# A change to a kernel

A Trainium2 kernel in raw Bass. Each change is traced through the code before it is run; then its result is given, and at the end why.

## The inputs

From the reference program:

~~~python
D_MODEL = 1024
BATCH = 1
SEQ = 512
DEPTH = 1
N_META = 16
CHUNK = 128
PAD = CHUNK - N_META
RET_HEADS = 4
RET_DK = D_MODEL // RET_HEADS
RET_DV = 2 * RET_DK
SB_HEADS = D_MODEL // 64
SB_DH = 64
D_FF = -(-8 * D_MODEL // (3 * 256)) * 256
ROPE_BASE = 10000.0
NORM_EPS = 1e-6
GN_EPS = 1e-5
PROJ_SPLIT = (
    RET_HEADS * RET_DK,
    RET_HEADS * RET_DK,
    RET_HEADS * RET_DV,
    RET_HEADS * RET_DV,
    SB_HEADS * SB_DH,
    SB_HEADS * SB_DH,
    SB_HEADS * SB_DH,
    D_MODEL,
    D_MODEL,
)
PROJ_WIDTH = sum(PROJ_SPLIT)
HEAD_DIM = 64
MIX_WIDTH = D_MODEL
W_A = MIX_WIDTH // 2
W_B = MIX_WIDTH - W_A
N_HEADS_A = W_A // HEAD_DIM
N_HEADS_B = W_B // HEAD_DIM
CONV_A_WIDTH = 3
CONV_B_WIDTH = 31
IN_PROJ_WIDTH = 3 * W_A + 2 * W_B
D_FF_2 = ((8 * D_MODEL // 3 + 255) // 256) * 256
RMS_EPS = 1e-6
LN_EPS = 1e-5
_drawn_inputs = setup_inputs
def setup_inputs(seed=0):
    out = dict(first_inputs(seed))
    for name, value in second_inputs(seed + 1).items():
        if name != "x":
            out[name + "_2"] = value
    return out
def setup_inputs(seed=0):
    import zlib
    import numpy as np
    out = dict(_drawn_inputs(seed))
    spreads = {}
    factors = {'norm_mix_post': 2.669,
     'norm_ffn_pre': 2.716,
     'norm_ffn_post': 12.965,
     'conv_b_bias_2': 43.416,
     'ln_b_gain_2': 155.24,
     'ln_b_bias_2': 200.0,
     'pre_mix_norm_2': 4.566,
     'post_mix_norm_2': 15.38,
     'pre_ffn_norm_2': 3.675,
     'post_ffn_norm_2': 17.784,
     'meta_tokens_2': 2.678}
    for name, (base, spread) in spreads.items():
        noise = np.random.default_rng([zlib.crc32(name.encode()), seed]).standard_normal(out[name].shape)
        drawn = base * np.exp(spread * noise) if base else spread * noise
        out[name] = __import__('jax').numpy.asarray(drawn.astype(out[name].dtype))
    for name, factor in factors.items():
        out[name] = (out[name] * factor).astype(out[name].dtype)
    return out
~~~

## The kernel

This version passes the check below. Parts that the changes do not touch are left out, as marked.

~~~python
from contextlib import ExitStack
import numpy as np
import concourse.bass as bass
from concourse import mybir
F32 = mybir.dt.float32
F32R = mybir.dt.float32r
ACT = mybir.ActivationFunctionType
ALU = mybir.AluOpType
P = 128
D = 1024
DT = D // P
SEQ = 512
# ... lines 13 to 116 left out
def added(u):
    return type(u) is int and ADDED[0] <= u < ADDED[1]
class Place:
# ... lines 120 to 132 left out
    def strip(self, j):
        return self.s0 + j - self.per_s * self.first + self.per_s * self.i
# ... lines 135 to 145 left out
    def before(self, j):
        return self.strip(j) + 1 - (FF_REACH[self.phase.removesuffix("_2"), j] if self.depth == 7 else self.depth)
class Steps:
    def __init__(self, sem, names):
        self.sem, self.names, self.n = sem, list(names), 0
        self.index = {x: k for k, x in enumerate(self.names)}
        assert len(self.index) == len(self.names)
    def at(self, name, i=0):
        return self.index[name] + 1 + len(self.names) * i
    def step(self, name):
        want = self.names[self.n % len(self.names)]
        assert name == want, (name, want)
        self.n += 1
        return self.sem, 1
def build(nc, units, xfm, meta2, consts, dec, vecs, out):
# ... lines 161 to 163 left out
    def sem(name):
        return ctx.enter_context(nc.semaphore(name))
# ... lines 166 to 189 left out
    Q_two = sb("Q_two", [P, 2, 2, SEQ], F32R, quad)
# ... lines 191 to 270 left out
    wx_lo = [sb(f"wx_lo{n}", [P, 3, UNIT // 4], F32R, ffns) for n in range(2)]
    up_in = sb("up_in", [P, 2, SEQ], F32, ffns)
    T3_raw = up_in[:, :, :].rearrange("p a (b c) -> p (a b) c", b=2)
    ffns.close()
    conv_sig = sb("conv_sig", [P, 2, FULL])
    glu = sb("glu", [P, CT, TAPS_B - 1 - META + FULL])
    glu_val = sb("glu_val", [P, 2, FULL])
    c_in = sb("c_in", [P, 2, FULL])
    u_in = sb("u_in", [P, 2, FULL])
    b_in = sb("b_in", [P, 2, SEQ])
    c_sum = u_in[:, :, 0:SEQ]
    z = sb("z", [P, CT, SEQ])
    y2_hi = sb("y2_hi", [P, DT, SEQ], F32R, align=512)
    y2_lo = sb("y2_lo", [P, DT, SEQ], F32R, align=512)
    consts_in = sem("consts_in")
    rot_in = sem("rot_in")
    cmat_ready = sem("cmat_ready")
    w_loaded = [sem("w_loaded0"), sem("w_loaded1")]
    w_hi_ready = sem("w_hi_ready")
    w_lo_ready = sem("w_lo_ready")
    w_neg_ready = sem("w_neg_ready")
    w_lo_added = [sem("w_lo_added0"), sem("w_lo_added1")]
    strip_done = sem("strip_done")
    strip_free = sem("strip_free")
    x_in = [sem(f"x_in{n}") for n in range(4)]
    vec_in = sem("vec_in")
    ones_ready = sem("ones_ready")
    x_loaded = sem("x_loaded")
    decay_loaded = sem("decay_loaded")
    memset_done = sem("memset_done")
    keys_padded = sem("keys_padded")
    stored = sem("stored")
    sq_done = sem("sq_done")
    sq_added = sem("sq_added")
    std_ready = sem("std_ready")
    norm_scaled = sem("norm_scaled")
    x_hi_ready = sem("x_hi_ready")
    x_lo_ready = sem("x_lo_ready")
    post_done = sem("post_done")
    half_done = sem("half_done")
    acc_half = sem("acc_half")
    sq_half = sem("sq_half")
    sq_half_added = sem("sq_half_added")
    sum_half = sem("sum_half")
    std_half = sem("std_half")
    scaled_half = sem("scaled_half")
    post_half = sem("post_half")
    x_hi_half = sem("x_hi_half")
    x_lo_half = sem("x_lo_half")
    sq_pre = sem("sq_pre")
    sum_pre = sem("sum_pre")
    std_pre = sem("std_pre")
    scaled_pre = sem("scaled_pre")
    x_hi_pre = sem("x_hi_pre")
    x_lo_pre = sem("x_lo_pre")
    km_ready = sem("km_ready")
    k_high = sem("k_high")
    k_twice = sem("k_twice")
    q_high = sem("q_high")
# ... lines 330 to 339 stand in the diff
    v_act = Steps(sem("v_act"), ["V_hi0", "VM_hi", "V_hi1"])
    v_dve = Steps(sem("v_dve"), ["V_lo0", "VM_lo"])
    hd_act = Steps(sem("hd_act"), ["abs1", "abs2", "abs0", "exp1", "exp0", "ln1", "ln0", "hi1", "hi0", "later_hi", "all_hi",
                                   "a_part1", "a_part2", "a_hi1", "a_part0", "a_hi0"])
    hd_dve = Steps(sem("hd_dve"), ["sp1", "sp2", "sp0", "sp_lo1", "later2", "later1", "sp_lo0", "later_lo", "all", "all_lo",
                                   "a_lo1", "a_lo0"])
    hd_pe = Steps(sem("hd_pe"), ["scores", "logs1", "logs0"])
    t_act = Steps(sem("t_act"), ["RQ_hi0", "RQ_hi1", "RK_hi0", "RK_hi1"])
    t_dve = Steps(sem("t_dve"), ["q_cos", "q_sin", "q_r1", "q_r2", "q_lo",
                                 "k_cos", "k_sin", "k_r1", "k_r2", "k_lo", "k_meta"])
    r_act = Steps(sem("r_act"), ["S_hi", "SM_hi", "V_hi0", "V_hi1", "V_hi2", "V_hi3", "VM_hi",
                                 "g_sig0", "g_sig1", "g_sig2", "g_sig3",
                                 "y_sq0", "y_sq1", "y_sq2", "y_sq3", "ln", "std",
                                 "z_hi0", "z_hi1", "z_hi2", "z_hi3"])
    r_dve = Steps(sem("r_dve"), ["S0", "S1", "S2", "S3", "SM", "S_lo", "SM_lo", "VM_lo",
                                 "y0", "y1", "y2", "y3", "ys1", "ys2", "ys3",
                                 "yc0", "yc1", "yc2", "yc3", "sqs1", "sqs2", "sqs3", "yg",
                                 "z0", "z1", "z_lo0", "z2", "z_lo1", "z3", "z_lo2", "z_lo3"])
    r_pe = Steps(sem("r_pe"), ["scores", "v_half", "v_meta", "y", "mean", "var"])
    premixed = sem("premixed")
    mixed = sem("mixed")
    quad_ready = sem("quad_ready")
    gate_used = sem("gate_used")
    logit_gate = sem("logit_gate")
    m_split_hi = sem("m_split_hi")
    m_split_lo = sem("m_split_lo")
    f_act = Steps(sem("f_act"), ["sig0", "sig1", "M_hi"])
    f_dve = Steps(sem("f_dve"), ["act0", "act1", "prod", "M_lo"])
    g_dve = Steps(sem("g_dve"), ["g1", "g0"])
    c7_pe = Steps(sem("c7_pe"), ["P6", "P7", "P5"])
    c7_act = Steps(sem("c7_act"), ["a"])
    c7_dve = Steps(sem("c7_dve"), ["u2", "u3", "c22"])
    t_sums = Steps(sem("t_sums"), ["b12", "t1", "t2", "t4", "t3", "t1_lo", "t2_lo", "t4_lo", "t3_lo"])
    t_high = Steps(sem("t_high"), ["t1_hi", "t2_hi", "t4_hi", "t3_hi"])
    wx_first = Steps(sem("wx_first"), ["s3", "s1"])
    wx_second = Steps(sem("wx_second"), ["s2", "s4"])
    wx_hi_ready = sem("wx_hi_ready")
    wx_lo_ready = sem("wx_lo_ready")
    eps_ready = sem("eps_ready")
    eps_added = sem("eps_added")
    acc_zero = sem("acc_zero")
    ret_zero = sem("ret_zero")
    c_act = Steps(sem("c_act"), ["y_hi0", "y_hi1", "y_hi2", "y_hi3", "zsq0", "zsq1", "zsq2", "zsq3", "ln", "std",
                                 "sig0", "lin0", "sig1", "lin1", "zhi0", "sig2", "lin2", "zhi1",
                                 "sig3", "lin3", "zhi2", "zhi3"])
    short = [f"ca{c}_{k}" for k in range(TAPS_A) for c in range(2)]
    c_dve = Steps(sem("c_dve"), ["pad", "glu0", "glu1", "glu2", "glu3", "u0", "u1"] + short + ["ya0", "ya1", "u2", "u3"]
                  + ["2nd" + x for x in short] + ["ya2", "ya3"]
                  + ["zp0", "zp1", "zc0", "zc1", "zc2", "zq0", "zc3", "zq1"]
                  + [f"{x}{t}" for x in ("zn", "yb") for t in range(CT)])
    c_pe = Steps(sem("c_pe"), [f"{x}{t}" for x in ("mean", "var") for t in range(2)])
    y2_ready = sem("y2_ready")
    conv_step = sem("conv_step")
    def place_of(u, ring):
        for phase in ("ffn0", "ffn0_2"):
            n = u - START[phase][0] if type(u) is int else -1
            if n in (0, 1):
                return first_hi[n], first_lo[n]
        return w_hi[ring][:, :], w_lo[ring][:, :]
# ... lines 399 to 439 left out
    def _(sync):
# ... lines 441 to 450 left out
        def load(u, slot, less):
            sync.wait_ge(w_hi_ready, u - 1)
            if type(u) is int and added(u - 2):
# ... lines 454 to 501 left out
    def _(pool):
# ... lines 503 to 522 left out
        for n in range(2):
# ... lines 524 to 530 left out
            def first_sums(at, j, idx):
# ... lines 532 to 534 left out
                if not (type(idx) is int and idx == 0):
# ... lines 536 to 553 left out
    def _(pe):
# ... lines 555 to 567 left out
        def take(at, s, after_wide=None):
            if after_wide is not None and after_wide < 3:
                pe.wait_ge(strip_free, at.strip(s) - (1, 2, 2)[after_wide])
            elif not (type(at.strip(s)) is int and at.strip(s) < at.depth):
                pe.wait_ge(strip_free, at.before(s))
        def unit(at, j, s, kind, width, x, cs=None, ready=None, after_wide=False, together=2):
# ... lines 574 to 576 left out
            cs = range(STRIPS[kind]) if cs is None else cs
            groups = [cs[:together]] + [[c] for c in cs[together:]] if ready else [[c] for c in cs]
            halves = [(0, HALF), (HALF, FULL)] if width == FULL else [(META, FULL)]
            for group in groups:
                for c in group:
                    take(at, s + c, c if after_wide else None)
                for k in range(tiles):
                    if ready and group is groups[0]:
# ... lines 585 to 661 left out
        def value_strip(at, j, s, half, meta):
# ... lines 663 to 667 left out
            for nb, col, x in parts:
                for k in range(DT):
                    end = half == 1 and x is parts[-1][2] and k == DT - 1
# ... lines 671 to 673 left out
            if half == 0:
                rows = meta.stop - meta.start
                for k in range(DT):
                    for y in w:
                        m = nc.tensor.matmul(psum[0:rows, at.bank(s) + 1, 0:256], XM[:, k, meta], y[:, k, :],
                                             start=k == 0 and y is w[0], stop=k == DT - 1 and y is w[1],
                                             skip_group_check=True)
                m.then_inc(strip_done, 1)
        def key_strip(at, j, s, ready=None, first=False):
            weights_ready(at, j)
            take(at, s)
            w = [ring3(r[at.ring(j)], "P") for r in (w_hi, w_lo)]
            for k in range(DT):
                if ready:
                    pe.wait_ge(*ready(k))
                last = k == DT - 1
                for n, (a, b) in enumerate(((0, HALF), (HALF, FULL))):
                    mm3(psum[:, at.bank(s) + n, 0:HALF], [y[:, k, 0:P] for y in w], from_x(k, a, b),
                        k == 0, last, (strip_done, 1) if last and n else None)
                if first:
                    mm3(psum[:, at.bank(s + 1), :], [y[:, k, P:2 * P] for y in w], from_x(k, META, FULL),
                        k == 0, last, (strip_done, 1) if last else None)
        def scores(t, r, at, s, g, p):
            if r:
                pe.wait_ge(strip_free, at.strip(s) + 1)
            else:
                pe.wait_ge(q_low, p + 1)
            pe.wait_ge(k_twice, 2 * p + r + 1)
            if not (type(g) is int and g == 0):
                pe.wait_ge(hd_act.sem, hd_act.at("a_part0", g - 1))
            for b in range(BLOCKS):
                dst = psum[:, 4 + KEY_BANK[b], KEY_COL[b]:KEY_COL[b] + KEY_LEN[b]]
                for n, keys in enumerate((K_hi, K_lo)):
                    nc.tensor.matmul(dst, keys[:, t, r, META + b * P:META + (b + 1) * P], Q_two[:, t, r, b * P:SEQ],
                                     start=b < 3 and n == 0, stop=False, skip_group_check=True)
                if b < 2:
                    nc.tensor.matmul(psum[:, 4 + b, 0:P], cmat[:, C_IDENT, :], cmat[:, C_BLOCKED, :],
                                     start=False, stop=False, skip_group_check=True)
            diagonals = psum[:, 6, :].rearrange("p (n c) -> p n c", c=P)[:, 0:3:2, :]
            m = nc.tensor.matmul(diagonals, cmat[:, C_IDENT, :], cmat[:, C_BLOCKED:C_BLOCKED + 2, :],
                                 start=False, stop=False, skip_group_check=True)
            m.then_inc(*hd_pe.step("scores"))
        def logs(g):
            def add_to(b, c0, which, hi, lo, cols):
                for x in (hi, lo):
                    m = nc.tensor.matmul(psum[:, 4 + b, c0:c0 + cols.stop - cols.start], cmat[:, which, :], x[:, cols],
                                         start=False, stop=False, skip_group_check=True)
                return m
            pe.wait_ge(hd_dve.sem, hd_dve.at("sp_lo1", g))
            add_to(1, 0, C_TRI, sp_hi, sp_lo, slice(KEY_OFF[1], KEY_OFF[2]))
            add_to(1, P, C_ALL, sp_hi, sp_lo, slice(KEY_OFF[2], KEY_OFF[3]))
            add_to(1, 2 * P, C_ALL, sp_hi, sp_lo, slice(KEY_OFF[3], PACKED))
            add_to(2, 0, C_TRI, sp_hi, sp_lo, slice(KEY_OFF[2], PACKED))
            add_to(2, P, C_ALL, sp_hi, sp_lo, slice(KEY_OFF[3], PACKED)).then_inc(*hd_pe.step("logs1"))
            pe.wait_ge(hd_dve.sem, hd_dve.at("sp_lo0", g))
            add_to(0, 0, C_TRI, sp_hi, sp_lo, slice(0, KEY_OFF[1]))
            pe.wait_ge(hd_dve.sem, hd_dve.at("later_lo", g))
            nc.tensor.matmul(psum[:, 4, P:SEQ], cmat[:, C_ALL, :], later_hi, start=False, stop=False, skip_group_check=True)
            nc.tensor.matmul(psum[:, 4, P:SEQ], cmat[:, C_ALL, :], later_lo, start=False, stop=False,
# ... lines 733 to 738 stand in the diff
                                         start=r == 0 and n == 0, stop=False, skip_group_check=True)
            m.then_inc(*mk_pe.step("m_scores"))
        def meta_logs(r, p, g):
            if r == 0:
                pe.wait_ge(mk_dve.sem, mk_dve.at("m_lo", p))
                for x in (m_hi, m_lo):
                    nc.tensor.matmul(psum[0:MROWS, 7, :], cmat[:, C_TRI_META, 0:MROWS], x[:, :], start=False,
                                     stop=False, skip_group_check=True)
            pe.wait_ge(hd_dve.sem, hd_dve.at("all_lo", g))
            for x in (sp_all_hi, sp_all_lo):
                m = nc.tensor.matmul(psum[0:MROWS, 7, :], cmat[:, C_ROWS, MROWS * r:MROWS * (r + 1)], x[:, :], start=False,
                                     stop=False, skip_group_check=True)
            if r == 1:
                m.then_inc(*mk_pe.step("m_rows"))
        def outputs(t, r, g, p):
            pe.wait_ge(hd_dve.sem, hd_dve.at("a_lo1", g))
            if r:
                pe.wait_ge(y_head, g)
            elif not (type(p) is int and p == 0):
                pe.wait_ge(y_out, p)
            for b in (1, 2, 3, 0):
                if b == 0:
                    pe.wait_ge(hd_dve.sem, hd_dve.at("a_lo0", g))
                cols = slice(KEY_OFF[b], KEY_OFF[b] + KEY_LEN[b])
                both = V_parts[:, 2 * b + t, r, :, :].rearrange("p n c -> p (n c)")
                nc.tensor.matmul(psum[:, 3, b * P:SEQ], both, a_hi[:, cols], start=b == 1, stop=False, skip_group_check=True)
                m = nc.tensor.matmul(psum[0:SB_DH, 3, b * P:SEQ], V_hi[:, 2 * b + t, r, :], a_lo[:, cols], start=False,
                                     stop=b == 0, skip_group_check=True)
            m.then_inc(head_out, 1)
        def meta_outputs(t, p):
# ... lines 769 to 775 stand in the diff
            for c in cs:
                if c != 2:
                    pe.wait_ge(strip_free, at.strip(4 + c) - (1 if c < 2 else 2))
                for k in range(2):
                    mm3(psum[:, QUAD_BANKS[c % 3], 0:SEQ], [x[:, k, c * P:(c + 1) * P] for x in w],
                        (Y_hi[:, k, :], Y_lo[:, k, :]), k == 0, k == 1, (strip_done, 1) if k else None)
        def quad_body(at, i, has_d, has_next):
            g, p = 4 * i, 2 * i
            dj, ds = 2, 4
            nj, ns = 3, 12 if has_d else 6
            value_strip(at, 0, 0, 0, slice(0, MROWS))
            if not has_d:
                meta_scores(0, 0)
            logs(g)
            value_strip(at, 0, 1, 1, None)
            meta_logs(0, p, g)
            scores(0, 1, at, -1, g + 1, p)
            pe.wait_ge(v_dve.sem, v_dve.at("VM_lo", i))
            pe.wait_ge(strip_free, at.strip(1) + 1)
            outputs(0, 0, g, p)
            key_strip(at, 1, 2)
            logs(g + 1)
            unit(at, 1, 2, "P", SEQ, from_x, [1])
# ... lines 799 to 806 stand in the diff
            else:
                unit(at, dj, ds, "P", SEQ, from_x, [0])
            logs(g + 2)
            if has_d:
                quad_strips(at, range(4, 8))
            else:
                unit(at, dj, ds, "P", SEQ, from_x, [1])
            meta_logs(0, p + 1, g + 2)
            scores(1, 1, at, 3, g + 3, p + 1)
            outputs(1, 0, g + 2, p + 1)
            if has_next:
                key_strip(at, nj, ns)
            else:
                unit(at, nj, ns, "P", SEQ, from_x, [0])
            logs(g + 3)
            unit(at, nj, ns, "P", SEQ, from_x, [1])
            meta_logs(1, p + 1, g + 3)
# ... lines 824 to 832 stand in the diff
        pe.wait_ge(cmat_ready, 1)
        pe.wait_ge(keys_padded, 2)
        scores(0, 0, at, 1, 0, 0)
        pe.wait_ge(quad_ready, 2)
        pe.wait_ge(keys_padded, 8)
        quad_body(Place("quad_first"), 0, False, True)
        with pe.Fori(1, QUADS - 1) as i:
            quad_body(Place("quads", i, 4, 14, first=1), i, True, True)
        quad_body(Place("quad_last"), QUADS - 1, True, False)
        at = Place("quad_end").four()
        pe.wait_ge(strip_free, at.strip(0))
        unit(at, 0, 0, "D", SEQ, seq_of(Y_hi, Y_lo), None, counted(y_lo_ready, 2 * QUADS - 2), False, 3)
        def gates(phase):
            at = Place(phase)
            for j in range(2):
                unit(at, j, 2 * j, "P", SEQ, from_x)
        def ret_values(at, n, i):
            weights_ready(at, n)
            w = [ring3(r[at.ring(n)], "R") for r in (w_hi, w_lo)]
            for b in range(BLOCKS):
                if n == 0 and b < 2:
                    take(at, b)
                x = split(X_hi, X_lo, ALL, ALL, slice(META + b * P, META + (b + 1) * P))
                for k in range(4):
                    end = n == 1 and k == 3
                    mm3(psum[:, b, :], (x[0][:, 4 * n + k], x[1][:, 4 * n + k]), (w[0][:, k, :], w[1][:, k, :]),
                        n == 0 and k == 0, end, (strip_done, 1) if end else None)
            if n == 0:
                pe.wait_ge(r_dve.sem, r_dve.at("SM", i))
            for k in range(4):
                for y in w:
                    m = nc.tensor.matmul(psum[0:2 * META, 7, :], XM[:, 4 * n + k, META:3 * META], y[:, k, :],
                                         start=n == 0 and k == 0 and y is w[0], stop=n == 1 and k == 3 and y is w[1],
                                         skip_group_check=True)
            m.then_inc(*r_pe.step("v_meta" if n else "v_half"))
        def ret_scores(i):
            pe.wait_ge(t_dve.sem, t_dve.at("k_meta", i))
            for b in range(BLOCKS):
                for t in range(2):
                    mm3(psum[:, 4 + KEY_BANK[b], KEY_COL[b]:KEY_COL[b] + KEY_LEN[b]],
                        split(RK_hi, RK_lo, ALL, t, slice(META + b * P, META + (b + 1) * P)),
                        split(RQ_hi, RQ_lo, ALL, t, slice(b * P, SEQ)), t == 0 and b < 3, t == 1)
            for t in range(2):
                mm3(psum[0:2 * META, 7, :],
                    split(RKM_hi, RKM_lo, ALL, t, ALL),
                    split(RQ_hi, RQ_lo, ALL, t, ALL), t == 0, t == 1,
                    r_pe.step("scores") if t else None)
        def mean():
            nc.tensor.matmul(psum[:, 4, :], ones[:, :], S_f[:, 0:SEQ], start=True, stop=True)\
                .then_inc(*r_pe.step("mean"))
        def var():
            nc.tensor.matmul(psum[:, 5, :], ones[:, :], S_f[:, 0:SEQ], start=True, stop=True)\
                .then_inc(*r_pe.step("var"))
        def head_body(at, i, has_next):
            for n in range(2):
                ret_values(at, n, i)
            for n in range(2):
                unit(at, 2 + n, 4 + 2 * n, "P", SEQ, from_x)
            pe.wait_ge(r_dve.sem, r_dve.at("VM_lo", i))
# ... lines 892 to 899 left out
            kw = FULL if has_next else SEQ
# ... lines 901 to 908 left out
            if has_next:
# ... lines 910 to 918 left out
        at = Place("head0")
# ... lines 920 to 926 left out
        def out_product(phase, x, n, ready=None):
# ... lines 928 to 931 left out
            for c in range(2):
                pe.wait_ge(strip_free, at.strip(2 + c) + 1)
# ... lines 934 to 1057 left out
        at = Place("conv_b")
# ... lines 1059 to 1078 left out
        at = Place("conv_a")
# ... lines 1080 to 1082 left out
        at = Place("w_out2_a").eight()
# ... lines 1084 to 1098 left out
        at = Place("w_out2_b").eight()
# ... lines 1100 to 1105 left out
        for c in range(4):
            pe.wait_ge(*((acc_half, Early(5).tile(6)) if c == 3 else (strip_free, at.strip((0, 2, 3)[c]) + 1)))
# ... lines 1108 to 1112 left out
    def _(act):
        def a(out_, in_, f, **kw):
            return nc.scalar.activation(out_, in_, f, **kw)
        def split_hi(at, j):
            act.wait_ge(w_loaded[at.ring(j)], 16 * (at.loads(j) + 1))
            u = at.unit(j)
            if type(u) is int and added(u + 2):
                a(w_lo[at.ring(j)][:, :], w_raw[at.ring(j)][:, :], ACT.Copy, scale=-1.0).then_inc(w_neg_ready, 1)
            a(place_of(at.unit(j) + 2, at.ring(j))[0], w_raw[at.ring(j)][:, :], ACT.Copy).then_inc(w_hi_ready, 1)
        def strips(at, s, n=1):
            act.wait_ge(strip_done, at.strip(s) + n)
        def norm(n, src, width, k_split=None, first=None):
# ... lines 1125 to 1138 left out
            if width == FULL:
                dst, ps = wide(std[:, :]), psum[:, 6:8, 0:HALF]
            else:
                dst, ps = std[:, 0:SEQ], psum[:, 6, :]
            if n:
                act.wait_ge(norm_scaled, scaled(n))
            eps = "no_eps" if n % 4 == 3 else "norm_eps"
            a(dst, ps, ACT.Ln, scale=1.0 / D, bias=g_col(eps, 0)).then_inc(std_ready, 1)
            act.wait_ge(std_ready, 2 * n + 1)
            a(dst, dst, ACT.Exp, scale=-0.5).then_inc(std_ready, 1)
            if n % 4 == 2:
                a(eps_v[:, :], ps, ACT.Identity, scale=NORM_EPS / P, bias=g_col("eps_v", 0)).then_inc(eps_ready, 1)
            if k_split is not None:
                for k in range(DT):
                    act.wait_ge(norm_scaled, scaled(n) + k + 1)
                    a(X_hi[:, k, 0:width] if width == FULL else X_hi[:, k, META:FULL],
                      normed[:, k % 2, 0:width], ACT.Copy).then_inc(x_hi_ready, 1)
        def squares(n, tile, width, ready, then=None):
            def src(k):
                ready(k)
                dst = sq[:, k % 2, 0:width]
                if k == 0 and n != 4:
                    dst = normed[:, 0, :] if n == 0 else sq_sum if n % 2 else h_sq[:, :]
                a(dst, tile(k), ACT.Square).then_inc(sq_done, 1)
                if then:
                    then(k)
            return src
        def use(functions):
            act.preload_act_table_set({"ln, exp": "natural_log_exp_and_others",
                                       "sigmoid": "sigmoid_and_others"}[functions])
        norm(0, squares(0, lambda k: h[:, k, :], FULL, lambda k: act.wait_ge(x_in[k // 2], 16)), FULL, 0)
        act.wait_ge(consts_in, 16)
        a(cmat[:, :, :].rearrange("p a b -> p (a b)"), acc[:, 0:2, :].rearrange("p a b -> p (a b)")[:, 0:N_CMAT * P],
          ACT.Copy).then_inc(cmat_ready, 1)
        H1, H0 = slice(SEQ, PACKED), slice(0, SEQ)
        def softplus(g):
            act.wait_ge(hd_pe.sem, hd_pe.at("scores", g))
            for n in (1, 2, 0):
                bank, off, w = PARTS[n]
                a(sp[:, off:off + w], psum[:, 4 + bank, 0:w], ACT.Abs).then_inc(*hd_act.step(f"abs{n}"))
            for n, cols, ready in ((1, H1, "abs2"), (0, H0, "abs0")):
                act.wait_ge(hd_act.sem, hd_act.at(ready, g))
                a(sp[:, cols], sp[:, cols], ACT.Exp, scale=-1.0).then_inc(*hd_act.step(f"exp{n}"))
            for n, cols in ((1, H1), (0, H0)):
                act.wait_ge(hd_act.sem, hd_act.at(f"exp{n}", g))
                a(sp[:, cols], sp[:, cols], ACT.Ln, bias=g_col("one", 0)).then_inc(*hd_act.step(f"ln{n}"))
            for n, cols, ready in ((1, H1, "sp2"), (0, H0, "sp0")):
                act.wait_ge(hd_dve.sem, hd_dve.at(ready, g))
                a(sp_hi[:, cols], sp[:, cols], ACT.Copy).then_inc(*hd_act.step(f"hi{n}"))
            act.wait_ge(hd_dve.sem, hd_dve.at("later1", g))
            a(later_hi, sp[:, SEQ:SEQ + LATER].rearrange("p (a b) -> p a b", a=DT), ACT.Copy).then_inc(*hd_act.step("later_hi"))
        def weights(g):
            act.wait_ge(hd_dve.sem, hd_dve.at("all", g))
            a(sp_all_hi[:, :], sp[:, 0:SEQ], ACT.Copy).then_inc(*hd_act.step("all_hi"))
            for half, cols, parts in ((1, H1, (1, 2)), (0, H0, (0,))):
                act.wait_ge(hd_pe.sem, hd_pe.at(f"logs{half}", g))
                for n in parts:
                    bank, off, w = PARTS[n]
                    a(a_f[:, off:off + w], psum[:, 4 + bank, 0:w], ACT.Exp).then_inc(*hd_act.step(f"a_part{n}"))
# ... lines 1198 to 1203 stand in the diff
            a(m_f[0:MROWS, :], m_f[0:MROWS, :], ACT.Exp, scale=-1.0).then_inc(*mk_act.step("m_exp"))
            act.wait_ge(mk_act.sem, mk_act.at("m_exp", p))
            a(m_f[0:MROWS, :], m_f[0:MROWS, :], ACT.Ln, bias=g_col("one", 0)[0:MROWS]).then_inc(*mk_act.step("m_ln"))
            act.wait_ge(mk_dve.sem, mk_dve.at("m_sp", p))
            a(m_hi[0:MROWS, :], m_f[0:MROWS, :], ACT.Copy).then_inc(*mk_act.step("m_hi"))
        def meta_weights(p):
            act.wait_ge(mk_pe.sem, mk_pe.at("m_rows", p))
            a(m_f[0:MROWS, :], psum[0:MROWS, 7, :], ACT.Exp).then_inc(*mk_act.step("am_exp"))
            act.wait_ge(mk_act.sem, mk_act.at("am_exp", p))
            a(m_hi[0:MROWS, :], m_f[0:MROWS, :], ACT.Copy).then_inc(*mk_act.step("am_hi"))
        def halves(r):
            return (slice(SB_DH * x, SB_DH * (x + 1)) for x in (r, 1 - r))
        def key_hi(t, at, s, r):
            own, other = halves(r)
            strips(at, s)
            a(wide(K_hi[own, t, r, :]), strip_view(at.bank(s), FULL)[own], ACT.Copy).then_inc(k_high, 1)
        def key_twice(t, r, p):
            own, other = halves(r)
            act.wait_ge(k_high, 2 * p + r + 1)
            a(K_hi[other, t, r, :], as_f32(K_hi[own, t, r, :]), ACT.Copy).then_inc(k_twice, 1)
        def query_hi(t, at, s, r):
            own, other = halves(r)
            strips(at, s)
            a(Q_two[own, t, r, :], psum[own, at.bank(s), :], ACT.Copy, scale=SB_DH ** -0.5).then_inc(q_high, 1)
        def value_hi(at, half):
            strips(at, half)
            a(V_hi[:, 4 * half:4 * half + 4, :, :],
              psum[:, at.bank(half), :].rearrange("p (a r c) -> p a r c", r=2, c=SB_DH), ACT.Copy)\
                .then_inc(*v_act.step(f"V_hi{half}"))
            if half == 0:
                act.wait_ge(strip_free, at.strip(0) + 1)
                a(VM_hi[0:MROWS, :, :], VM[0:MROWS, :, :], ACT.Copy).then_inc(*v_act.step("VM_hi"))
        def lower_rows(g):
            act.wait_ge(head_out, g + 1)
            if not (type(g) is int and g == 0):
                act.wait_ge(y_head, g)
            a(Y_low, psum[SB_DH:P, 3, :], ACT.Copy).then_inc(y_lower, 1)
        def y_hi(t, p):
            act.wait_ge(y_out, p + 1)
            a(Y_hi[:, t, :], Y[:, :], ACT.Copy).then_inc(y_hi_ready, 1)
        def quad_body(at, i, has_d, has_next):
            g, p = 4 * i, 2 * i
            nj, ns = 3, 12 if has_d else 6
            softplus(g)
            if not has_d:
                act.wait_ge(w_hi_ready, 2)
                split_hi(Place("quad_start"), 0)
            meta_softplus(p)
            if has_d:
                y_hi(1, p - 1)
            value_hi(at, 0)
            weights(g)
            value_hi(at, 1)
            split_hi(at, 0)
            softplus(g + 1)
            lower_rows(g)
            for r in range(2):
                key_hi(1, at, 2, r)
                key_twice(1, r, p + 1)
# ... lines 1263 to 1271 left out
            strips(at, ns - 1)
# ... lines 1273 to 1276 left out
            if has_next:
                for r in range(2):
                    key_hi(0, at, ns, r)
                    key_twice(0, r, p + 2)
            weights(g + 3)
            if has_next:
                for r in range(2):
                    query_hi(0, at, ns + 1, r)
            meta_weights(p + 1)
            lower_rows(g + 3)
            strips(at, ns + 1)
            split_hi(at, nj)
        at = Place("quad_start")
# ... lines 1290 to 1302 left out
        at = Place("quad_end")
# ... lines 1304 to 1326 left out
        def head_body(at, i, has_next):
# ... lines 1328 to 1347 left out
            if has_next:
                use("ln, exp")
            else:
                act.wait_ge(strip_free, at.strip(8))
# ... lines 1352 to 1358 left out
            if has_next:
# ... lines 1360 to 1374 left out
            if not has_next:
# ... lines 1376 to 1380 left out
            if has_next:
# ... lines 1382 to 1386 left out
        at = Place("head0")
# ... lines 1388 to 1395 left out
        at = Place("head_out")
# ... lines 1397 to 1401 left out
        def full_square(n, k, at):
            act.wait_ge(strip_free, at.strip(k) + 1)
# ... lines 1404 to 1406 left out
        def half_square(n, k, part, at):
            e, cols = Early(n), TOKENS[part]
            if part:
                act.wait_ge(strip_free, at.strip(k) + 1)
# ... lines 1411 to 1435 left out
        at = Place("w_out")
# ... lines 1437 to 1459 left out
        def ffn(tag, n):
            def sigmoids(at, s, i):
                for c in range(2):
                    act.wait_ge(strip_free, at.strip(s + c) + 1)
# ... lines 1464 to 1570 left out
        at = Place("ffn_end")
# ... lines 1572 to 1613 left out
        at = Place("conv_b")
        def take(at, s, n, f, dst, free=None):
# ... lines 1616 to 1630 left out
        at = Place("conv_a")
# ... lines 1632 to 1640 left out
        at = Place("w_out2_a").eight()
# ... lines 1642 to 1671 left out
        at = Place("w_out2_b")
# ... lines 1673 to 1700 left out
    def _(dve):
# ... lines 1702 to 1706 left out
        def strips(at, s, n=1):
            dve.wait_ge(strip_done, at.strip(s) + n)
# ... lines 1709 to 1772 left out
        def half_strip(n, at, k, part, copy=False):
# ... lines 1774 to 1826 left out
            add_squares(n + 1, DT - 2)
            if n == 5:
                split_lo(at, 0)
            split_lo(at, 1)
        for k in range(1, DT - 1):
            add_squares(0, k)
        first_hi_of(0)
        first_lo_of(0)
        dve.wait_ge(vec_in, 16)
        for n in range(4):
            dve.wait_ge(x_in[n], 16)
        norm_split(0, 0, FULL, "pre_mix")
        first_hi_of(1)
        dve.wait_ge(consts_in, 16)
        def softplus(g, first=None, between=None, then=None):
            if first:
                first()
            for n in (1, 2, 0):
                bank, off, w = PARTS[n]
                if n != 2:
                    dve.wait_ge(hd_act.sem, hd_act.at(f"ln{n}", g))
                stt(sp[:, off:off + w], psum[:, 4 + bank, 0:w], 0.0, sp[:, off:off + w], ALU.max, ALU.add)\
                    .then_inc(*hd_dve.step(f"sp{n}"))
            if between:
                between()
            def low(n, cols):
                dve.wait_ge(hd_act.sem, hd_act.at(f"hi{n}", g))
                v.tensor_tensor(sp_lo[:, cols], sp[:, cols], as_f32(sp_hi[:, cols]), ALU.subtract)\
                    .then_inc(*hd_dve.step(f"sp_lo{n}"))
            def behind(b):
                own = slice(KEY_OFF[b] + P, KEY_OFF[b + 1])
                v.tensor_tensor(sp[:, own], sp[:, own], sp[:, KEY_OFF[b + 1]:KEY_OFF[b + 1] + KEY_LEN[b + 1]], ALU.add)\
                    .then_inc(*hd_dve.step(f"later{b}" if b else "all"))
            low(1, slice(SEQ, PACKED))
            dve.wait_ge(hd_dve.sem, hd_dve.at("sp_lo1", g))
            behind(2)
            dve.wait_ge(hd_dve.sem, hd_dve.at("later2", g))
            behind(1)
            low(0, slice(0, SEQ))
            dve.wait_ge(hd_act.sem, hd_act.at("later_hi", g))
            tiles = [x.rearrange("p (a b) -> p a b", a=DT) for x in (later_lo, sp[:, SEQ:SEQ + LATER])]
            v.tensor_tensor(tiles[0], tiles[1], as_f32(later_hi), ALU.subtract)\
                .then_inc(*hd_dve.step("later_lo"))
            if then:
                then()
            dve.wait_ge(hd_dve.sem, hd_dve.at("sp_lo0", g))
            behind(0)
        def weights(g, before=None):
            dve.wait_ge(hd_act.sem, hd_act.at("all_hi", g))
            v.tensor_tensor(sp_all_lo[:, :], sp[:, 0:SEQ], as_f32(sp_all_hi[:, :]), ALU.subtract)\
                .then_inc(*hd_dve.step("all_lo"))
            for half, cols in ((1, slice(SEQ, PACKED)), (0, slice(0, SEQ))):
                if before:
                    before(half)
                dve.wait_ge(hd_act.sem, hd_act.at(f"a_hi{half}", g))
                v.tensor_tensor(a_lo[:, cols], a_f[:, cols], as_f32(a_hi[:, cols]), ALU.subtract)\
                    .then_inc(*hd_dve.step(f"a_lo{half}"))
        def meta_softplus(p, between=None):
            dve.wait_ge(mk_act.sem, mk_act.at("m_ln", p))
# ... lines 1886 to 1891 stand in the diff
            dve.wait_ge(mk_act.sem, mk_act.at("am_hi", p))
            v.tensor_tensor(m_lo[0:MROWS, :], m_f[0:MROWS, :], as_f32(m_hi[0:MROWS, :]), ALU.subtract).then_inc(*mk_dve.step("am_lo"))
        def head_rows(r, g, p):
            dve.wait_ge(y_lower, g + 1)
            if r == 0 and not (type(p) is int and p == 0):
# ... lines 1897 to 1903 stand in the diff
            dve.wait_ge(y_hi_ready, p + 1)
            v.tensor_tensor(Y_lo[:, t, :], Y[:, :], as_f32(Y_hi[:, t, :]), ALU.subtract).then_inc(y_lo_ready, 1)
        def halves(r):
            return (slice(SB_DH * x, SB_DH * (x + 1)) for x in (r, 1 - r))
        def key_low(t, at, s, r, p):
            own, other = halves(r)
            dve.wait_ge(k_high, 2 * p + r + 1)
            ins = v.tensor_tensor(wide(K_lo[own, t, r, :]), strip_view(at.bank(s), FULL)[own],
                                  wide(as_f32(K_hi[own, t, r, :])), ALU.subtract)
            if r:
                ins.then_inc(strip_free, 1)
        def key_lo(t, at, s, p):
            for r in range(2):
                key_low(t, at, s, r, p)
            dve.wait_ge(mk_pe.sem, mk_pe.at("m_scores", p - 1))
            meta_keys_of(t, at, s)
        def meta_keys_of(t, at, s):
            dve.wait_ge(strip_free, at.strip(s) + 1)
            for r in range(2):
                own, other = halves(r)
                for dst, rows, x in ((KM_hi, own, K_hi), (KM_hi, other, K_hi), (KM_lo, own, K_lo)):
                    ins = v.tensor_copy(dst[rows, r, :].rearrange("p (h r m) -> p h r m", h=2, r=2)[:, :, r, :],
                                        as_f32(x[own, t, r, 0:META]).unsqueeze(1).broadcast_to([SB_DH, 2, META]))
            ins.then_inc(km_ready, 1)
        def query_low(t, at, s, r, p):
            own, other = halves(r)
            dve.wait_ge(q_high, 2 * p + r + 1)
            stt(Q_two[other, t, r, :], psum[own, at.bank(s), :], SB_DH ** -0.5,
                as_f32(Q_two[own, t, r, :]), ALU.mult, ALU.subtract).then_inc(strip_free if r else q_low, 1)
        def query_lo(t, at, s, p):
            for r in range(2):
                query_low(t, at, s, r, p)
        def value_lo(at, half, i):
            dve.wait_ge(v_act.sem, v_act.at(f"V_hi{half}", i))
            blocks = (slice(None), slice(4 * half, 4 * half + 4), slice(None), slice(None))
            ins = v.tensor_tensor(V_lo[blocks],
                                  psum[:, at.bank(half), :].rearrange("p (a r c) -> p a r c", r=2, c=SB_DH),
                                  as_f32(V_hi[blocks]), ALU.subtract)
            if half:
                ins.then_inc(strip_free, 1)
                return
            ins.then_inc(*v_dve.step("V_lo0"))
            own = slice(0, MROWS)
            of_head = vec[own, VEC["head_rows"]:VEC["head_rows"] + 2]
            v.tensor_tensor(VM[own, :, :].rearrange("p t (r c) -> p t r c", r=2),
                            psum[own, at.bank(0) + 1, 0:2 * P].rearrange("p (t r c) -> p t r c", t=2, r=2),
                            of_head.unsqueeze(1).unsqueeze(3).broadcast_to([MROWS, 2, 2, SB_DH]), ALU.mult)\
                .then_inc(strip_free, 1)
            dve.wait_ge(v_act.sem, v_act.at("VM_hi", i))
            v.tensor_tensor(VM_lo[own, :, :], VM[own, :, :], as_f32(VM_hi[own, :, :]), ALU.subtract)\
                .then_inc(*v_dve.step("VM_lo"))
        def add_up(dst, at, s, ms, norm=None):
            for n, m in enumerate(ms):
                strips(at, s + n)
                v.tensor_tensor(dst[:, m, :], dst[:, m, :], strip_view(at.bank(s + n), SEQ), ALU.add)\
                    .then_inc(strip_free, 1)
                if norm and m == 1 and norm % 4 == 3:
                    dve.wait_ge(sq_done, DT * norm + 1)
                    dve.wait_ge(eps_ready, norm // 4 + 1)
# ... lines 1963 to 1971 left out
        def quad_body(at, i, has_d, has_next):
            g, p = 4 * i, 2 * i
            nj, ns = 3, 12 if has_d else 6
# ... lines 1975 to 2013 left out
            if has_next:
                key_lo(0, at, ns, p + 2)
            else:
                take_logit(2, ns)
            weights(g + 3)
            if has_next:
                query_lo(0, at, ns + 1, p + 2)
            else:
                take_logit(3, ns + 1)
# ... lines 2023 to 2025 left out
            if has_next:
                split_lo(at, nj)
        dve.wait_ge(quad_ready, 2)
        at = Place("quad_start")
# ... lines 2030 to 2043 left out
        at = Place("quad_end").four()
# ... lines 2045 to 2048 left out
        def gates(phase, use_gate):
            at = Place(phase)
            for m in range(DT):
                if m < 4:
                    dve.wait_ge(logit_gate, m + 1)
                else:
                    dve.wait_ge(strip_free, at.strip(m - 4) + 1)
# ... lines 2056 to 2066 left out
        def second_tile(x, s, width, at, i, hi, lo):
# ... lines 2068 to 2077 left out
            dve.wait_ge(strip_free, at.strip(s) + 1)
# ... lines 2079 to 2091 left out
        def head_body(at, i, has_next):
# ... lines 2093 to 2130 left out
            if has_next:
# ... lines 2132 to 2139 left out
            if has_next:
# ... lines 2141 to 2158 left out
            if has_next:
# ... lines 2160 to 2166 left out
            else:
                for n in range(3):
                    ms = range(3 * n, min(3 * n + 3, DT))
                    for m in ms:
                        dve.wait_ge(strip_free, at.strip(8 + m) + 1)
# ... lines 2172 to 2177 left out
        at = Place("head0")
# ... lines 2179 to 2193 left out
        at = Place("head_out").four()
# ... lines 2195 to 2198 left out
        for m in range(DT):
# ... lines 2200 to 2205 left out
            dve.wait_ge(strip_free, at.strip(m) + 1)
# ... lines 2207 to 2227 left out
        def ffn(tag, n):
# ... lines 2229 to 2238 left out
            def ups(at, s, i):
# ... lines 2240 to 2244 left out
                dve.wait_ge(strip_free, at.strip(s + 1) + 1)
# ... lines 2246 to 2328 left out
            def corner21(at, s, dst):
                strips(at, s + 1)
                dve.wait_ge(strip_free, at.strip(s) + 1)
                stt(dst[:, 1, 0:HT], psum[:, at.bank(s + 1), 0:HT], -1.0, dst[:, 0, HT:SEQ], ALU.mult, ALU.subtract)\
                    .then_inc(strip_free, 1)
            def corner12(at, s, dst):
                strips(at, s + 2)
                dve.wait_ge(strip_free, at.strip(s + 1) + 1)
                v.tensor_tensor(dst[:, 0, HT:SEQ], dst[:, 0, HT:SEQ], psum[:, at.bank(s + 2), 0:HT], ALU.add)\
                    .then_inc(strip_free, 1)
            def deviate(at, s, k, c):
                dve.wait_ge(strip_free, at.strip(s + 2 - c) + 1)
# ... lines 2341 to 2354 left out
            def prod(at, s, k):
                corner21(at, s, up_in)
                corner12(at, s, up_in)
                dve.wait_ge(strip_free, at.strip(s + 2) + 1)
# ... lines 2359 to 2491 left out
        def gated_linear(t):
            dve.wait_ge(strip_free, Place("conv_b").strip(2 * t + 1) + 1)
# ... lines 2494 to 2496 left out
        def short_conv(half):
            at, o = Place("conv_a"), 6 * half
            dve.wait_ge(strip_free, at.strip(o + 3) + 1)
# ... lines 2500 to 2513 left out
        def y_a(half):
            at, o = Place("conv_a"), 6 * half
            dve.wait_ge(strip_free, at.strip(o + 5) + 1)
# ... lines 2517 to 2572 left out
        at = Place("w_out2_b").eight()
        split_lo(at, 0)
        dve.wait_ge(strip_free, at.strip(0))
# ... lines 2576 to 2720 left out
~~~

## The check

Each version is built for the chip and then run in the instruction-level simulator with its race detector on. The run must end, and the outputs must be finite and agree with the reference within bounds. A version can fail by a data race, a semaphore race, a deadlock, NaN or inf, wrong values, a read of memory that it has not written, or a refusal by the build. The simulator fills memory that was never written with NaN and refuses most reads of bytes that still belong to an earlier tile. The race detector takes semaphore waits and drains, with what follows from them, as order. Queue order serves between TensorE's matmuls and transposes, except in the row-tile case below; on another engine it does not order a compute instruction's write after an earlier compute instruction's read, whatever the distance. It also counts as data races, when nothing orders them, two engines on one PSUM bank and 32-partition quadrant, reads included; two matmuls from different row tiles of one tiling mode into one bank and quadrant; and two Pool instructions in which different Q7 cores both read or both write the same 16 partitions, the cores being counted from each operand's start partition. A wait on an engine's compute instruction covers its earlier compute instructions. Most reads of SBUF or PSUM bytes last written under another tensor's name are refused, padding included.

## Change 1, to the kernel above

~~~diff
--- before.py
+++ after.py
@@ -330,10 +330,11 @@
     q_low = sem("q_low")
     mk_act = Steps(sem("mk_act"), ["m_abs", "m_exp", "m_ln", "m_hi", "am_exp", "am_hi"])
     mk_dve = Steps(sem("mk_dve"), ["m_sp", "m_lo", "am_lo"])
-    mk_pe = Steps(sem("mk_pe"), ["m_scores", "m_rows", "y_meta"])
+    mk_pe = Steps(sem("mk_pe"), ["m_scores", "m_rows"])
     head_out = sem("head_out")
     y_lower = sem("y_lower")
     y_head = sem("y_head")
+    meta_out = sem("meta_out")
     y_out = sem("y_out")
     y_hi_ready = sem("y_hi_ready")
     y_lo_ready = sem("y_lo_ready")
@@ -733,6 +734,8 @@
                              skip_group_check=True).then_inc(*hd_pe.step("logs0"))
         def meta_scores(t, p):
             pe.wait_ge(km_ready, p + 1)
+            if not (type(p) is int and p == 0):
+                pe.wait_ge(mk_act.sem, mk_act.at("am_exp", p - 1))
             for r in range(2):
                 for n, keys in enumerate((KM_hi, KM_lo)):
                     m = nc.tensor.matmul(psum[0:MROWS, 7, :], keys[:, r, :], Q_two[:, t, r, :],
@@ -769,7 +772,7 @@
             pe.wait_ge(mk_dve.sem, mk_dve.at("am_lo", p))
             pe.wait_ge(y_head, 2 * p + 2)
             mm3(psum[:, 3, :], split(VM_hi, VM_lo, ALL, t, ALL), (m_hi[:, :], m_lo[:, :]), True, True,
-                mk_pe.step("y_meta"))
+                (meta_out, 1))
         def quad_strips(at, cs):
             weights_ready(at, 2)
             w = [ring3(r[at.ring(2)], "D") for r in (w_hi, w_lo)]
@@ -799,8 +802,9 @@
             meta_logs(1, p, g + 1)
             outputs(0, 1, g + 1, p)
             scores(1, 0, at, 3, g + 2, p + 1)
+            pe.wait_ge(strip_free, at.strip(3) + 1)
+            meta_scores(1, p + 1)
             meta_outputs(0, p)
-            meta_scores(1, p + 1)
             if has_d:
                 pe.wait_ge(y_lo_ready, p)
                 quad_strips(at, range(4))
@@ -824,9 +828,10 @@
             outputs(1, 1, g + 3, p + 1)
             if has_next:
                 scores(0, 0, at, ns + 1, g + 4, p + 2)
+            if has_next:
+                pe.wait_ge(strip_free, at.strip(ns + 1) + 1)
+                meta_scores(0, p + 2)
             meta_outputs(1, p + 1)
-            if has_next:
-                meta_scores(0, p + 2)
         at = Place("quad_start")
         key_strip(at, 0, 0, counted(x_lo_ready, 0), True)
         keep_warm(9, 7)
@@ -1198,6 +1203,9 @@
                 act.wait_ge(hd_act.sem, hd_act.at(f"a_part{parts[-1]}", g))
                 a(a_hi[:, cols], a_f[:, cols], ACT.Copy).then_inc(*hd_act.step(f"a_hi{half}"))
         def meta_softplus(p):
+            if not (type(p) is int and p == 0):
+                act.wait_ge(mk_dve.sem, mk_dve.at("am_lo", p - 1))
+                act.wait_ge(meta_out, p)
             act.wait_ge(mk_pe.sem, mk_pe.at("m_scores", p))
             a(m_f[0:MROWS, :], psum[0:MROWS, 7, :], ACT.Abs).then_inc(*mk_act.step("m_abs"))
             act.wait_ge(mk_act.sem, mk_act.at("m_abs", p))
@@ -1886,6 +1894,8 @@
             stt(m_f[0:MROWS, :], psum[0:MROWS, 7, :], 0.0, m_f[0:MROWS, :], ALU.max, ALU.add).then_inc(*mk_dve.step("m_sp"))
             if between:
                 between()
+            if not (type(p) is int and p == 0):
+                dve.wait_ge(meta_out, p)
             dve.wait_ge(mk_act.sem, mk_act.at("m_hi", p))
             v.tensor_tensor(m_lo[0:MROWS, :], m_f[0:MROWS, :], as_f32(m_hi[0:MROWS, :]), ALU.subtract).then_inc(*mk_dve.step("m_lo"))
         def meta_weights(p):
@@ -1897,7 +1907,7 @@
                 dve.wait_ge(y_lo_ready, p)
             v.tensor_tensor(Y[SB_DH * r:SB_DH * (r + 1), :], psum[0:SB_DH, 3, :], Y_low, ALU.add).then_inc(y_head, 1)
         def y_take(p):
-            dve.wait_ge(mk_pe.sem, mk_pe.at("y_meta", p))
+            dve.wait_ge(meta_out, p + 1)
             dve.wait_ge(y_head, 2 * p + 2)
             v.tensor_tensor(Y[:, :], Y[:, :], psum[:, 3, :], ALU.add).then_inc(y_out, 1)
         def y_lo(t, p):
~~~

### Trace

1. The hunks, in order.
- Semaphores: `mk_pe` shrinks to `["m_scores", "m_rows"]`, and a new semaphore `meta_out` appears.
- `meta_scores`: a new wait on `am_exp` of `p - 1` before the writes to PSUM bank 7.
- `meta_outputs`: its matmuls into bank 3 now increment `meta_out`.
- `quad_body` on PE, middle: a `strip_free` wait for strip 3, then `meta_scores(1, p + 1)`, now ahead of `meta_outputs(0, p)`.
- `quad_body` on PE, end: a wait for strip `ns + 1`, then `meta_scores(0, p + 2)`, now ahead of `meta_outputs(1, p + 1)`.
- ACT `meta_softplus`: waits on `am_lo` of `p - 1` and on `meta_out >= p`.
- DVE `meta_softplus`: waits on `meta_out >= p` before `m_lo`.
- `y_take`: waits on `meta_out >= p + 1`.

2. Does the two-name step list match the call order? In quad_first the calls are `meta_scores(0, 0)`, `meta_logs` (r=1 steps `m_rows`), `meta_scores(1, 1)`, `m_rows`, `meta_scores(0, 2)`. A loop trip goes rows, scores, rows, scores. quad_last goes rows, scores, rows. The names alternate strictly. The value of `m_scores` for p is 1+2p and of `m_rows` is 2+2p: at p=2 they are 5 and 6, and the fifth and sixth increments are those. `m_scores` at `p-1` in `key_lo` stays correct. `y_meta` has no printed user left; left-out lines are not judged.

3. `meta_out` counts once per `meta_outputs`, for p=0, 1, 2 and on. `y_take(0)` wants 1, `y_take(1)` wants 2. `meta_softplus(1)` wants 1, which is `meta_outputs(0, 0)`; `meta_softplus(2)` wants 2. Only PE increments it in the printed lines, with 1 from a matmul, so the increment fires at completion. `mm3` receives a (semaphore, amount) pair, the same form that `step` returned.

4. Bank 7: can the earlier `meta_scores(p + 1)` land on scores still being read? The reads for p are `m_abs` (ACT), `m_sp` (DVE) and `am_exp` (ACT). The new wait at p=1 is `mk_act.at("am_exp", 0)`, value 5; at p=2 it is 11. `am_exp` waited for `m_rows`, whose matmuls follow PE's wait for `m_lo`, and `m_lo` follows `m_hi`, which waited for `m_sp`. So all three reads are behind the wait. PE's own earlier bank 7 writes are ordered by its queue. Both the bank and the quadrant are clean.

5. Q_two: does `meta_scores(1, p + 1)` see both heads? It reads r=0 and r=1. `scores(1, 0, ...)` ahead of it only waits `q_low`, which is r=0. The r=1 half is signalled by `then_inc(strip_free if r else q_low, 1)`. The added `pe.wait_ge(strip_free, at.strip(3) + 1)` is the value that `scores(1, 1, at, 3, ...)` uses for the same half. At the tail the strip is `ns + 1`: 7 in quad_first and 13 in the loop; the next body's `scores(0, 1, at, -1, ...)` names strip -1, the same strip as 13 of 14. `query_low` waited on `q_high`, so ACT's half is included. This closes the read.

6. KM: `km_ready >= p + 1` is still first in `meta_scores`. Rewriting KM in `key_lo(..., p)` waits for `m_scores` of p-1, still the previous reader.

7. m_f: `m_abs` of p+1 overwrites what ACT's `am_hi` and DVE's `am_lo` read. Queue order would not settle ACT's own read-then-write, but `am_lo` waited on `am_hi`, and ACT now waits `am_lo` of p. Both readers are covered.

8. m_hi: PE's `meta_outputs(t, p)` reads it and may now run after `m_scores` of p+1 has been signalled. Could ACT write `m_hi` of p+1 under it? ACT waits `meta_out >= p + 1` at the head of `meta_softplus(p + 1)`, before all its writes. DVE's read of m_hi is covered by `am_lo`. At p+1=1 the value is 1, which the initial zero does not meet.

9. m_lo: DVE's new `m_lo` of p+1 waits `meta_out >= p + 1`, so PE's read has finished. The earlier write `am_lo` on DVE is ordered by the chain am_lo, ACT wait, `m_hi`, DVE wait.

10. What else leaned on `m_scores` implying a finished `meta_outputs`? VM_hi is rewritten in the next body by `value_hi`, after `strips(at, 0)`; that strip's matmuls follow `meta_outputs(1, p + 1)` on PE, which complete in program order. VM_lo follows VM_hi. Bank 3: `meta_outputs` still waits `y_head` of 2p+2, `y_take` waits its completion, and `outputs` of the next pair waits `y_out`. These hold.

11. Deadlock in the middle: PE now needs `km_ready` of p+2, `am_exp` of p and strip 3 before it can issue `meta_outputs(0, p)`. `am_exp` was already implied by the old wait on `am_lo`. Does ACT block first? `meta_softplus(p + 1)` formerly waited `m_scores` behind `meta_outputs`, so its new `meta_out` and `am_lo` waits ask for nothing that was not required before. Does DVE block in `y_take(p)` before giving PE the keys or the query? The middle of DVE's `quad_body` (lines 1975 to 2013) is left out. The passing code read Q_two r=1 with no direct wait, so the query came before `am_lo`, `y_head` or `km_ready`; the first two necessarily precede `y_take`. Only a `key_lo` placed after `y_take` could close a cycle, and no printed line shows that.

12. Deadlock at the tail, trip i=1 (p=2): DVE prints `key_lo(0, at, ns, p + 2)`, `weights(g + 3)`, `query_lo(0, at, ns + 1, p + 2)`, and then three hidden lines. Both PE conditions come from instructions ahead of those lines. `key_lo` needs `m_scores` of 3, issued at PE's middle. ACT prints key, weights, query, `meta_weights(p + 1)`, `lower_rows(g + 3)`, giving `am_exp` and what `y_head` needs before the next `meta_softplus`. PE has already issued strip `ns + 1` and `m_rows`. There is no cycle. In quad_last the scores are skipped and `meta_outputs` alone remains.

13. Operands, shapes and accumulation flags are unaltered, and the change adds no buffer. The riskiest access is the overwrite of m_hi and m_lo while the delayed meta output matmuls read them; `act.wait_ge(meta_out, p)` and `dve.wait_ge(meta_out, p)` close it. The remaining doubt is the hidden DVE middle. A pass is forecast.

Verdict before the run: it passes the check (chance of passing: 89 in 100).

### Result

The version passed the check.

## Why change 1 passed

A near version failed with a data race:

~~~text
RaceCondition: Single-core race (core 0)
READ(Q_two) without proper synchronization with prior op WRITE(Q_two) which is DVE instruction #81, but this READ is only synchronized with DVE instructions through #80.
Prior Instruction I-11561 : DVE TensorScalarPtr wait:S[q_high]>=4 out=[dt.float32r@Q_two_set+1536:[[2048, 64], [1, 512]]] in=[dt.float32@psum_set+263168:[[4096, 64], [1, 512]], 0.125, dt.float32@Q_two_set+132608:[[2048, 64], [1, 512]]] op0=AluOpType.mult reverse0=False op1=AluOpType.subtract reverse1=False apply_transpose=False is_tensor_scalar_addr=False is_scalar_tensor_tensor=True is_tensor_tensor_scan=False negate_second_output=False  update:S[strip_free]++1
[cut]
~~~

From that version to this one:

~~~diff
--- before.py
+++ after.py
@@ -803,4 +803,5 @@
             outputs(0, 1, g + 1, p)
             scores(1, 0, at, 3, g + 2, p + 1)
+            pe.wait_ge(strip_free, at.strip(3) + 1)
             meta_scores(1, p + 1)
             meta_outputs(0, p)
@@ -829,4 +830,5 @@
                 scores(0, 0, at, ns + 1, g + 4, p + 2)
             if has_next:
+                pe.wait_ge(strip_free, at.strip(ns + 1) + 1)
                 meta_scores(0, p + 2)
             meta_outputs(1, p + 1)
~~~

The easiest place to break was `Q_two`. `meta_scores(t, p)` reads both heads, but `scores(1, 0, ...)` just before it waits only on `q_low`, which covers r=0. The r=1 half is announced by `then_inc(strip_free if r else q_low, 1)`. It is covered by `pe.wait_ge(strip_free, at.strip(3) + 1)` in the middle and by the same wait on `ns + 1` at the tail.

The near version lacks exactly these two lines. Its message names a DVE write that waits for `q_high` >= 4, which is 2p + r + 1 with p=1, r=1. The output offset 1536 is t=1, r=1, and the update is `strip_free`. The reader is cut from the message. It is likely a matmul of `meta_scores(1, 1)` in the first body, ordered only through DVE #80. The tail line guards the same pattern and has no failing run of its own.

Before the change, `meta_outputs` came first, with its waits on `am_lo` and `y_head`. One of these likely ordered the query write, but the DVE lines there are left out. `km_ready` did not cover it, since the near version keeps that wait and still races. The deciding rule, that a cross-engine read needs a wait covering the write, comes from the stated check and the message. The delayed reads of `m_hi` and `m_lo` are closed by the waits on `meta_out`.

On a chip. No chip run of this version is shown, and a pass in the simulator leaves that open.

The trace in hindsight. The forecast was right. Step 5 decided it: the waits on strips 3 and `ns + 1` cover the r=1 half, and the near run shows the race without them. Recounted: `am_exp` is 5 at p=0 and 11 at p=1; `m_scores` and `m_rows` are 5 and 6 at p=2; `ns + 1` is 7 in the first body and 13 in the loop. Step 11 rested on left-out DVE lines and listed `km_ready` as one possible cover for the query; the near run rules that one out. The pass settles its doubt about a cycle in the hidden middle. Step 13 ranked `m_hi` and `m_lo` as riskiest; no run printed here tests those waits.

To carry over. When a block of matmuls is moved ahead of another on the TensorE queue, list the waits it leaves behind and check every half of each operand it reads, since the halves may be announced on different semaphores (`q_low` and `strip_free` here).
